# A change to a kernel

A Trainium2 kernel in raw Bass. Each change is traced through the code before it is run; then its result is given, and at the end why.

## The inputs

From the reference program:

~~~python
D_MODEL = 1024
BATCH = 1
SEQ = 256
DEPTH = 2
DEC_BATCH = 8
DEC_SEQ = 4
PAST_LEN = 1024
PAGE_SIZE = 128
N_EVEN = (DEPTH + 1) // 2
N_ODD = DEPTH // 2
H_A = 8
D_A = 64
Q_BLOCK = 128
MIX_A = H_A * D_A
H_B = 4
DK_B = 128
DV_B = 128
CONV_W = 4
DELTA_CHUNK = 64
CONV_DIM = H_B * (2 * DK_B + DV_B)
MIX_B = H_B * DV_B
MIX_EVEN = MIX_A + MIX_B
EVEN_WIDTHS = (MIX_A, MIX_A, MIX_A, H_A, CONV_DIM, H_B, H_B, MIX_B)
EVEN_PROJ = MIX_A * 3 + H_A + CONV_DIM + 2 * H_B + MIX_B
D_C = 2 * D_MODEL
H_C = 8
GD_C = D_C // H_C
CHUNK_C = 128
N_GROUPS = 4
EXPERTS_PER_GROUP = 8
N_EXPERTS = N_GROUPS * EXPERTS_PER_GROUP
TOP_K_INNER = 2
D_EXPERT = 256
EPS = 1e-6
kernel_name = 'fox_deltanet_gmlp_hmoe_step'
~~~

The reference program's inputs, by name, type and shape:

~~~text
x_prompt: float32 [1, 256, 1024]
x_sample: float32 [8, 4, 1024]
cache_k: float32 [1, 80, 128, 8, 64]
cache_v: float32 [1, 80, 128, 8, 64]
cache_logf: float32 [1, 80, 128, 8]
state_delta: float32 [1, 8, 4, 128, 128]
state_conv: float32 [1, 8, 3, 1536]
page_table: int32 [8, 8]
norm_mix: float32 [2, 1024]
norm_ffn: float32 [2, 1024]
norm_final: float32 [1024]
w_in_even: float32 [1, 1024, 3600]
w_out_even: float32 [1, 1024, 1024]
fox_forget_bias: float32 [1, 8]
dn_conv_w: float32 [1, 4, 1536]
dn_a_log: float32 [1, 4]
dn_dt_bias: float32 [1, 4]
dn_norm_w: float32 [1, 128]
w_in_odd: float32 [1, 1024, 4096]
gm_ln_w: float32 [1, 2048]
gm_ln_b: float32 [1, 2048]
gm_spatial_w: float32 [1, 8, 128, 128]
gm_spatial_b: float32 [1, 8, 128]
w_out_odd: float32 [1, 2048, 1024]
moe_router_group: float32 [2, 1024, 4]
moe_router_expert: float32 [2, 1024, 32]
moe_w_gate: float32 [2, 32, 1024, 256]
moe_w_up: float32 [2, 32, 1024, 256]
moe_w_down: float32 [2, 32, 256, 1024]
~~~

## The kernel

This version passes the check below. Parts that the changes do not touch are left out, as marked.

~~~python
from contextlib import ExitStack
import concourse.bass as bass
from concourse import mybir
F32 = mybir.dt.float32
I32 = mybir.dt.int32
ALU = mybir.AluOpType
ACT = mybir.ActivationFunctionType
AX = mybir.AxisListType
P = 128
D = 1024
KD = D // P
TP, NB, QS = 256, 8, 4
# ... lines 13 to 19 left out
HB, DB = 4, 128
# ... lines 21 to 26 left out
NE = NG * EG
# ... lines 28 to 40 left out
MSLOTS, RSLOTS = 3 * QE, 20
# ... lines 42 to 49 left out
SEMS = """x_loaded small_loaded rest_loaded pagetab_loaded ss_done rms_done h_ready hT_ps hT_dve hT_act
# ... lines 51 to 57 left out
 dl_o_ps dl_o dl_osq dl_oss_ps dl_mixed dl_vexp dl_su_ps dl_su dl_st_out
  x_new ws_loaded ws_ps ws_done   gm_v_ps gm_v gm_u_ps gm_u gm_sum gm_sq
 gm_m_ps gm_m up_home rr_rows gm_o_ps rl_ps rl_sb rt_e4x rank_ps flag_ready meta_rdy
 p_rdy p_chain pw_rdy spb_ps spb_ev g_ps xgd xga gu_ps silu act t_ps at_ev dn_ps y_ev o_ps xadd
 hot_ps hot_act side_dve wd_half wd_last part_loaded part_ps
 rr_done  out_misc s0_stored dve_chain act_chain pool_chain """.split()
class Named(dict):
    __getattr__ = dict.__getitem__
def build(nc, t):
    ctx = ExitStack()
    with ctx:
# ... lines 69 to 71 left out
        s_w = [ctx.enter_context(nc.semaphore(f"w_slot{i}")) for i in range(RSLOTS)]
# ... lines 73 to 78 left out
        arena = sb("arena", [P, RSLOTS * UNIT + 1441])
        ring = arena[:, 0:RSLOTS * UNIT].rearrange("p (s n) -> p s n", s=RSLOTS)
# ... lines 81 to 169 left out
        S0 = wk(0, NB * HB, P)
# ... lines 171 to 208 left out
        M = (RSLOTS - SLOTS) * UNIT
# ... lines 210 to 222 left out
        homes = [(cst[:, 512:1536], 4), (work[:, M + 384:M + 1408], 4), (lfp[:, :, :, :].rearrange("p a b c -> p (a b c)"), 2),
# ... lines 224 to 228 left out
        for tile_, n_pieces in homes:
            for piece in range(n_pieces):
                HOMES.append((len(HOMES) // KD, len(HOMES) % KD, tile_[:, DE * piece:DE * (piece + 1)], tile_, piece, n_pieces))
# ... lines 232 to 291 left out
        in_slot = [[w for p, w in enumerate(SEQ) if p % RSLOTS == sl and p not in (QE, QE + 1)] for sl in range(RSLOTS)]
        def place(what):
            sl = SEQ.index(what) % RSLOTS
# ... lines 295 to 315 left out
        def wait_moe(eng, layer, r, u):
            if isinstance(r, int) and u in AT_HOME:
                eng.wait_ge(s.up_home, 16 * len(homes) * (layer + 1))
            elif isinstance(r, int):
                wait_first(eng, layer, ("unit", u))
                if RSLOTS <= u < RSLOTS + QE:
# ... lines 322 to 380 left out
        def kt_count(n):
            return sum(kt_by_act(a) == kt_by_act(n) for a in range(n + 1))
        def decay_cols(i, w):
            return ps[0:TOK[i][1], 3, 16 * w + 4 * i:16 * w + 4 * i + 4]
        def row_bank_of(j):
            return (3, 4, 7, 4, 3, 4)[j]
        HOT_BANK = (5, 6, 7, 2)
        def row_bank(k):
            return 5 + k % 3
        block = ctx.enter_context(nc.Block())
        @block.sync
        def _(sp):
            for i, (r0, n) in enumerate(TOK):
                src = t["x_prompt"][0, r0:r0 + n, :] if i < 2 else t["x_sample"].rearrange("b q d -> (b q) d")
                sp.dma_start(x[0:n, i, :], src).then_inc(s.x_loaded, 16)
            small = [
                (cwr[0:48, :], t["dn_conv_w"][0].rearrange("w (c p) -> (w c) p", p=P)),
                (scin[0:24, :], t["state_conv"][0].rearrange("b w c -> (b w) c")),
                (biasrow[:, 0:8], t["fox_forget_bias"][0:1, :].partition_broadcast(P)),
                (biasrow[:, 8:12], t["dn_dt_bias"][0:1, :].partition_broadcast(P)),
                (alog, t["dn_a_log"][0:1, :].partition_broadcast(P)),
                (onw, t["dn_norm_w"][0].rearrange("(p o) -> p o", o=1)),
            ]
            assert len(small) + 2 == SMALL
            for dst, src in small:
                sp.dma_start(dst, src).then_inc(s.small_loaded, 16)
            def load(sl, src):
                sp.dma_start(ring[:, sl, :].rearrange("p (a b) -> p a b", a=src.shape[1]) if len(src.shape) == 3
                             else ring[:, sl, :], src).then_inc(s_w[sl], 16)
            def even_used(u):
                if u < 14:
                    sp.wait_ge(s.proj_ps, 2 * (u + 1))
                elif u < 17:
                    sp.wait_ge(s.w_used, u - 13)
                else:
                    sp.wait_ge(s.gm_o_ps, 5)
            def odd_used(j):
                if j < 8:
                    sp.wait_ge(s.gm_v_ps, v_no("s0" if j < 4 else "s1"))
                elif j < 16:
                    sp.wait_ge(s.gm_u_ps, 2 * (j - 8) + 2)
                elif j < 23:
                    sp.wait_ge(s.w_used, 3 + j - 15)
                else:
                    sp.wait_ge(s.gm_o_ps, 10)
            def place_of(u, r=0):
                q, j = u // MSLOTS, u % MSLOTS
                if j >= 2 * QE:
                    return QE * q + j - 2 * QE
                return QE * q + [w for w in range(QE) if u in (gate_no(r, q, w), up_no(r, q, w))][0]
            def moe_load(layer, r, u, which=None):
                j = u % MSLOTS
                e = place_of(u, r)
                gates = [gate_no(r, u // MSLOTS, w) for w in range(QE)]
                m = WD if j >= 2 * QE else WG if u in gates else WU
                w = m[layer, e:e + 1] if which is None else m[layer, bass.ds(which, 1)]
                load(moe_slot(r, u), w.rearrange("e (p k) f -> p (e k f)", p=P))
            def down_cols(layer, u, which, part):
                sl, cs = moe_slot(0, u), DOWN_COLS[part]
                sp.dma_start(ring[:, sl, :].rearrange("p (c d) -> p c d", c=FT)[:, :, cs],
                             WD[layer, bass.ds(which, 1)].rearrange("e (p c) d -> p (e c) d", p=P)[:, :, cs])\
                    .then_inc((s_w[sl], s.wd_half, s.wd_last)[part], 16)
            def up_half(layer, u, which, hf):
                sl, cs = moe_slot(0, u), slice(UNIT // 2 * hf, UNIT // 2 * (hf + 1))
                sp.dma_start(ring[:, sl, cs], WU[layer, bass.ds(which, 1)].rearrange("e (p k) f -> p (e k f)", p=P)[:, cs])\
                    .then_inc(s.part_loaded if hf else s_w[sl], 16)
            def first_free(layer, u):
                old = u - RSLOTS
                q, j = old // MSLOTS, old % MSLOTS
                if old in [gate_no(0, 0, w) for w in range(QE)]:
                    sp.wait_ge(s.part_ps, 6 * layer + 4)
                elif j < 2 * QE:
                    sp.wait_ge(s.gu_ps, past(layer, 0, NQ, q + 1))
                else:
                    sp.wait_ge(s.dn_ps, past(layer, 0, NQ, q + 1))
                if place_of(old) == X_EXPERT:
                    sp.wait_ge(s.hot_ps, 4 * layer + (2 if j < 2 * QE else 3))
            def round_free(layer, r, u):
                q, j = u // MSLOTS, u % MSLOTS
                if j == 0:
# ... lines 461 to 470 stand in the diff
                        c0 = KD * e + k0 - at
                        sp.dma_start(tile_[:, DE * c0:DE * (c0 + k1 - k0)],
                                     WU[layer, e:e + 1].rearrange("e (p k) f -> p (e k f)", p=P)[:, DE * k0:DE * k1])\
                            .then_inc(s.up_home, 16)
            def fill_even():
                def over_weights(*us):
                    for u in us:
                        even_used(EVEN_UNITS - SLOTS + (u - EVEN_UNITS) % SLOTS)
                        moe_load(0, 0, in_slot[u][0][1])
                over_weights(2, 3, 4, 5)
                sp.wait_ge(s.dl_oss_ps, 1)
# ... lines 482 to 500 stand in the diff
                        odd_used(ODD_UNITS - SLOTS + u)
                        moe_load(1, 0, in_slot[u][0][1])
                sp.wait_ge(s.gm_sum, 6)
                for u in (14, 15):
                    moe_load(1, 0, u)
                over_weights(0)
                sp.wait_ge(s.gm_m, mix_no(NU - 1) + 1)
                for u in (11, 12, 13, 16):
                    moe_load(1, 0, u)
                sp.wait_ge(s.out_misc, 16 * 13)
                for u in (8, 9, 10):
                    moe_load(1, 0, u)
                over_weights(1, 2, 3)
                moe_load(1, 0, 17)
                over_weights(4, 5, 6, 7)
# ... lines 516 to 522 stand in the diff
                m = WD if j >= 2 * QE else WG if u in gates else WU
                sl, cs = moe_slot(0, u), slice(UNIT // 4 * qr, UNIT // 4 * (qr + 1))
                sp.dma_start(ring[:, sl, cs], m[layer, e:e + 1].rearrange("e (p k) f -> p (e k f)", p=P)[:, cs])\
                    .then_inc(s_w[sl] if qr == 3 else s.part_loaded, 16)
            def first_loads(layer):
                for qr in range(3):
                    sp.wait_ge(s.part_ps, 6 * layer + 1 + qr)
                    for u in range(RSLOTS, RSLOTS + QE):
                        refill_quarter(layer, u, qr)
                for u in range(RSLOTS, RSLOTS + QE):
                    first_free(layer, u)
                    refill_quarter(layer, u, 3)
                for u in range(RSLOTS + QE + len(AT_HOME), MOE_UNITS):
                    if u == MSLOTS * X_TURN + len(AT_HOME):
                        sp.wait_ge(s.flag_ready, layer + 1)
                    which = None
                    if u >= MSLOTS * X_TURN:
                        which = sp.value_load(perm[0:1, place_of(u):place_of(u) + 1], min_val=0, max_val=NE - 1)
                    first_free(layer, u)
                    if u < MOE_UNITS - 2 * QE:
                        moe_load(layer, 0, u, which)
                    elif u < MOE_UNITS - QE:
                        up_half(layer, u, which, 0)
                    else:
                        if u == MOE_UNITS - QE:
                            for v in range(MOE_UNITS - 2 * QE, MOE_UNITS - QE):
                                up_half(layer, v, sp.value_load(perm[0:1, place_of(v):place_of(v) + 1], min_val=0,
                                                                max_val=NE - 1), 1)
                        down_cols(layer, u, which, 0)
                for part in (1, 2):
                    for u in range(MOE_UNITS - QE, MOE_UNITS):
                        down_cols(layer, u, sp.value_load(perm[0:1, place_of(u):place_of(u) + 1], min_val=0, max_val=NE - 1),
                                  part)
            def odd_load(j):
                load(oslot(j), odd_src[j])
            def odd_first(r):
                sp.wait_ge(s.gu_ps, past(0, r, NQ, NQ))
                for j in range(SLOTS):
                    odd_load(j)
            def final_weights(r):
                sp.wait_ge(s.gu_ps, past(1, r, NQ, NQ))
                sp.dma_start(nfw, t["norm_final"].rearrange("(o d) -> o d", o=1).partition_broadcast(P))\
                    .then_inc(s.ws_loaded, 16)
            for u in range(SLOTS):
                load(u, even_src[u])
            rest = [(nw[:, 1, :], t["norm_ffn"][0].rearrange("(p k) -> p k", k=KD)),
                    (nw[:, 2, :], t["norm_mix"][1].rearrange("(p k) -> p k", k=KD)),
                    (nw[:, 3, :], t["norm_ffn"][1].rearrange("(p k) -> p k", k=KD))]
            for l in range(2):
                rest.append((wr[:, l, :, 0:NG], t["moe_router_group"][l].rearrange("(p k) g -> p k g", k=KD)))
                rest.append((wr[:, l, :, NG:NG + NE], t["moe_router_expert"][l].rearrange("(p k) g -> p k g", k=KD)))
            assert len(rest) == REST
            for dst, src in rest:
                sp.dma_start(dst, src).then_inc(s.rest_loaded, 16)
            for u in range(SLOTS, 14):
                even_used(u - SLOTS)
                load(u % SLOTS, even_src[u])
            sp.wait_ge(s.pagetab_loaded, 16)
            ck = t["cache_k"][0]
            pages = {}
            def page_no(t, bl):
                n = (4 * (t // NPAGE) + bl) * NPAGE + t % NPAGE
                return sp.value_load(ptab[0:1, n:n + 1], min_val=0, max_val=ck.shape[0] - 1)
            def k_batch(t):
                if t == 2:
                    sp.wait_ge(s.conv_raw, NCT)
                    sp.wait_ge(s.cs27, 2)
                elif t == 3:
                    sp.wait_ge(s.dl_ss_ps, 1)
                elif t > 3:
                    sp.wait_ge(s.kt_ps, 4 * (t - 4) + 4)
                for bl in range(4):
                    page = pages[t, bl] if (t, bl) in pages else page_no(t, bl)
                    sp.dma_start(kbuf[t % 4][bl:P:4].rearrange("p j c -> p (j c)"), ck[bass.ds(page, 1)]
                                 .rearrange("a (p j) h d -> (a p) (j h d)", j=4)).then_inc(s_k[t % 4], 16)
            for t_ in range(2 * NPAGE):
                if t_ == 4:
                    for t1 in range(4, 16):
                        for bl in range(4):
                            pages[t1, bl] = page_no(t1, bl)
# ... lines 603 to 608 left out
            sp.dma_start(S0[:, :, :], t["state_delta"][0].rearrange("b h k v -> k (b h) v")).then_inc(s.s0_loaded, 16)
            for layer in range(2):
# ... lines 611 to 615 left out
                with sp.If(more(sp, layer) > 0):
                    with sp.Fori(1, ROUNDS) as r:
                        for u in range(MOE_UNITS):
                            round_free(layer, r, u)
                            moe_load(layer, r, u)
# ... lines 621 to 646 left out
            for j, i in enumerate(ROWS_FIRST):
# ... lines 648 to 650 left out
                sp.dma_start(dst, htok[0:m, i, :]).then_inc(s.out_misc, 16)
            sp.wait_ge(s.out_misc, 16 * 16)
# ... lines 653 to 750 left out
        def _(pe):
# ... lines 752 to 819 left out
            def small_sums():
                pe.wait_ge(s.fz_copied, 4)
                for i, (r0, m) in enumerate(TOK):
# ... lines 823 to 1140 left out
            for i, (r0, m) in enumerate(TOK):
# ... lines 1142 to 1150 left out
            def from_states():
                for w in range(2):
                    for b in range(NB):
                        for h in range(HB):
                            last = mm(ps[TS * h:TS * (h + 1), 5 - w, 0:P], wqz[:, 2 * h + w, TS * b:TS * (b + 1)],
                                      S0[:, HB * b + h, :], start=b == 0, stop=b == NB - 1)
# ... lines 1157 to 1191 left out
            def state_change(j):
                q, h = j // HB, j % HB
                if j >= 2:
                    pe.wait_ge(s.dl_su, j - 1)
# ... lines 1196 to 1208 left out
            pe.wait_ge(s.dl_mixed, 3)
# ... lines 1210 to 1213 left out
            pe.wait_ge(s.dl_mixed, HB)
# ... lines 1215 to 1222 left out
            def moe(layer, n):
                pe.wait_ge(s.x_new, 3 * n - 1)
                for k in range(EARLY):
                    transpose_k(n, k, ROWS_FIRST[0:2])
                pe.wait_ge(s.x_new, 3 * n)
# ... lines 1228 to 1236 left out
                last.then_inc(s.rl_ps, 1)
# ... lines 1238 to 1240 left out
                last.then_inc(s.rl_ps, 1)
# ... lines 1242 to 1255 left out
                def round_(r, part, ask=None):
# ... lines 1257 to 1314 left out
                    def spread():
                        pe.wait_ge(s.meta_rdy, 2 * layer + 2)
                        rows_taken(1)
                        for a, src in enumerate((sp1, sp2, w1, w2)):
# ... lines 1319 to 1398 left out
                    def hot_in():
                        pe.wait_ge(s.side_dve, 4 * layer + 1)
                        rows_taken(X_TURN)
                        for i, (r0, m) in enumerate(TOK):
# ... lines 1403 to 1537 left out
            for ev in V_ORDER:
# ... lines 1539 to 1550 left out
                if ev == V_ORDER[1]:
                    pe.wait_ge(s.rr_rows, 1)
                    for i, (r0, m) in enumerate(TOK):
# ... lines 1554 to 1632 left out
        def _(act):
# ... lines 1634 to 1661 left out
            def norm_stats(n_):
                for j, i in enumerate(ROWS_FIRST):
                    act.wait_ge(s.x_new, 3 * (n_ - 1) + j + 1)
# ... lines 1665 to 1674 left out
            for j, i in enumerate(ROWS_FIRST):
# ... lines 1676 to 1723 left out
            def store_rows(i):
                r0, m = TOK[i]
                for nm, src in (("k", ktok), ("v", vtok)):
# ... lines 1727 to 1730 left out
                    act.dma_start(dst, src[0:m, i, :]).then_inc(s.out_misc, 16)
                dst = t["logf_prompt"][0, 0, r0:r0 + m] if i < 2 else t["logf_sample"][0].rearrange("b l h -> (b l) h")
                act.dma_start(dst, lf[0:m, i, :]).then_inc(s.out_misc, 16)
# ... lines 1734 to 1758 left out
            act.wait_ge(s.cst_done, 1)
            act.dma_start(t["conv_sample"][0].rearrange("b w c -> (b w) c"), cst[0:24, :]).then_inc(s.out_misc, 16)
            act.dma_start(t["conv_prompt"][0, 0], cst[24:27, :]).then_inc(s.out_misc, 16)
            def k_tile(m):
                act.wait_ge(s.kt_ps, m + 1)
                if m == 4:
                    act.wait_ge(s.out_misc, 16 * 11)
                if m >= 8 and m % 4 == 0:
                    act.wait_ge(s.kpage_free, m // 4 - 1)
                A_(kpT[m // 4 % 2][:, m % 4].rearrange("p c (b a) -> p c a b", b=4),
                   ps[:, kt_bank(m), :].rearrange("p (c a b) -> p c a b", c=NPAIR, b=4), ACT.Copy).then_inc(s.kt_act, 1)
            for grp in range(2):
                for m in range(36 * grp, 32 * grp + 32, 2):
                    k_tile(m)
                act.wait_ge(s.sa_max, grp + 1)
                for q in range(2):
                    A_(sS[:, 512 * q:512 * (q + 1)].rearrange("p (j a g) -> p j g a", j=4, g=4),
                       ps[:, q, :].rearrange("p (j g a) -> p j g a", j=4, g=4), ACT.Exp, bias=pmax[:, 16 + grp:17 + grp],
                       accum_out=psx[:, 3 * grp + q:3 * grp + q + 1]).then_inc(s.sa_exp, 1)
                A_(sS[:, 1024:1056], ps[:, 2, 0:TS], ACT.Exp, bias=pmax[:, 16 + grp:17 + grp],
                   accum_out=psx[:, 3 * grp + 2:3 * grp + 3]).then_inc(s.sa_exp, 1)
                act.wait_ge(s.sa_pt_ps, grp + 1)
                ch(A_(sPT[:, 0:8, :], ps[:, 5:7, :].rearrange("p a (b c) -> p (a b) c", c=P), ACT.Copy))
                A_(sPT[0:TS, 8, :], ps[0:TS, 7, 0:P], ACT.Copy).then_inc(s.sa_pt, 1)
            for i in range(3):
                m = TOK[i][1]
                act.wait_ge(s.dl_R_ps, i + 1)
                src = ps[:, i, :].rearrange("p (h c) -> p h c", h=HB)[:, :, 0:m]
                A_(eR[:, i, :, 0:m], src, ACT.Exp).then_inc(s.dl_eR, 1)
            act.wait_ge(s.dl_cols, 1)
            ch(A_(egc, gcc, ACT.Exp))
            A_(kdc, kdc, ACT.Exp).then_inc(s.dl_cols, 1)
            for i in range(3):
                m = TOK[i][1]
                act.wait_ge(s.dl_dt, 4 * (i + 1))
                A_(dDT[0:m, i, :, 0:m], dDT[0:m, i, :, 0:m], ACT.Exp).then_inc(s.act_ln, 1)
            def rows_copied(j):
                i, m = j // 2, TOK[j // 2][1]
                act.wait_ge(s.dl_tok_ps, j + 1)
                A_((ktok if j % 2 == 0 else vtok)[0:m, i, :], ps[0:m, row_bank_of(j), :], ACT.Copy).then_inc(s.dl_tok, 1)
            rows_copied(3)
            act.wait_ge(s.sa_o_ps, 4)
            for e in range(2):
                dst = mixT[64 * e:64 * e + 64, 0:NPAIR, TP + 16:TP + 32].rearrange("p c (b q) -> p c b q", b=4)
                for c in range(NPAIR):
                    src = ps[64 * e:64 * e + 64, 5, P * c:P * (c + 1)].rearrange("p (b j) -> p b j", b=4)
                    last = A_(dst[:, c], src[:, :, 8 * c + 4 * e:8 * c + 4 * e + 4], ACT.Copy)
                last.then_inc(s.sa_o, 1)
            rows_copied(4)
            rows_copied(5)
            act.wait_ge(s.dl_tok, 6)
            act.wait_ge(s.dl_scaled, 1)
            for i in range(3):
                m = TOK[i][1]
                for h in range(HB):
                    A_(kbe[0:m, i, h, :], kdt[0:m, i, h, :], ACT.Copy, scale=bex[0:m, i, h:h + 1])
                    A_(vb[0:m, i, h, :], vb[0:m, i, h, :], ACT.Copy, scale=beta[0:m, i, h:h + 1])
            act.wait_ge(s.dl_cols, 2)
            for i in range(3):
                m = TOK[i][1]
                for h in range(HB):
                    last = A_(kdt[:, i, h, :] if i < 2 else k4[TS * h:TS * (h + 1), :], kdt[0:m, i, h, :], ACT.Copy,
                              scale=kdc[0:m, i, h:h + 1])
            last.then_inc(s.dl_scaled, 1)
            for i in range(3):
                act.wait_ge(s.dl_w_ps, i + 1)
                src = ps[:, 2 * i + 1, :].rearrange("p (h c) -> p h c", h=HB)
                if i < 2:
                    A_(wkT[:, i], src, ACT.Copy).then_inc(s.dl_w, 1)
                else:
                    act.wait_ge(s.pool_chain, consts_made + 3)
                    A_(wqd[:, :, 0, :, 0:QS], src[:, :, 0:TS].rearrange("p h (b q) -> p h b q", q=QS), ACT.Copy).then_inc(s.dl_w, 1)
            act.wait_ge(s.dl_s_ps, 2)
            A_(q4, ps[:, 4, 0:P], ACT.Copy).then_inc(s.dl_w, 1)
            for h in range(HB):
                act.wait_ge(s.dl_o_ps, h + 1)
                A_(oT[:, h, :], ps[:, 6 + h % 2, 0:T], ACT.Copy).then_inc(s.dl_o, 1)
            act.wait_ge(s.dl_o, HB)
            A_(osq[:, :, :], oT[:, :, :], ACT.Square).then_inc(s.dl_osq, 1)
            act.wait_ge(s.dl_oss_ps, 1)
# ... lines 1839 to 1846 stand in the diff
                A_(lgT[0:36, 0:T], ps[0:36, 4, 0:T], ACT.Copy).then_inc(s.rl_sb, 1)
                for i in (2, 0, 1):
                    scale_rows(n_, i)
                act.wait_ge(s.rt_e4x, 2 * layer + 2)
                A_(e5, d5, ACT.Exp).then_inc(s.rl_sb, 1)
                def round_(r, part, ask=None):
                    first = isinstance(r, int)
                    def W(sm_, per, n):
                        act.wait_ge(sm_, past(layer, r, per, n))
                    def rows_in(q):
                        if first and q == 1:
                            act.wait_ge(s.meta_rdy, 2 * layer + 2)
                        for k in range(1, KD, 2):
                            W(s.g_ps, KD * NQ, KD * q + k + 1)
                            w = P + EC if first and q == X_TURN else P
                            A_(xgT[q % 2][:, k, 0:w], ps[:, row_bank(k), 0:w], ACT.Copy, scale=nw[:, n_, k:k + 1])\
                                .then_inc(s.xga, 1)
                    def turn(q):
                        if q == NQ - 2:
                            rows_in(q + 1)
                        W(s.gu_ps, NQ, q + 1)
                        if q:
                            W(s.act, NQ, q)
                        A_(sg, ps[:, q % 2, 0:DE], ACT.Silu).then_inc(s.silu, 1)
                        if first and q == X_TURN:
                            act.wait_ge(s.hot_ps, 4 * layer + 2)
                            A_(hot_sg, ps[:, (X_TURN + 1) % 2, 0:DE // QE], ACT.Silu).then_inc(s.hot_act, 1)
                        W(s.t_ps, NQ, q + 1)
                        A_(avT, ps[:, 2, 0:FT * P].rearrange("p (f c) -> p f c", f=FT), ACT.Copy)\
                            .then_inc(s.at_ev, 1)
                        if q < NQ - 2:
                            rows_in(q + 1)
                        if first and q == NQ - 1:
                            act.wait_ge(s.part_ps, 6 * layer + 5)
                        else:
                            W(s.dn_ps, NQ, q + 1)
                        A_(ysb[0], ps[:, 3, :], ACT.Copy).then_inc(s.y_ev, 1)
                        if first and q == NQ - 1:
                            W(s.dn_ps, NQ, q + 1)
                            A_(y_cols(slice(768, 1024)), ps[:, 2, 0:QC], ACT.Copy).then_inc(s.y_ev, 1)
                        if first and q == 0:
                            for a in (0, 2):
                                act.wait_ge(s.spb_ps, 4 * layer + a + 1)
                                A_(spb[:, a, :], ps[:, (5, 6, 7, 2)[a], 0:T], ACT.Copy).then_inc(s.spb_ev, 1)
                        if first and q == X_TURN - 1:
                            act.wait_ge(s.hot_ps, 4 * layer + 1)
                            A_(hot_pT, ps[:, 7, 0:T], ACT.Copy).then_inc(s.hot_act, 1)
                        if first and q == X_TURN:
                            act.wait_ge(s.hot_ps, 4 * layer + 3)
                            A_(hot_y, ps[:, 7, 0:QC], ACT.Copy).then_inc(s.hot_act, 1)
                    if part == "turns":
                        rows_in(0)
                        for q in range(SPLIT):
                            turn(q)
                            if ask and q == SPLIT - 2:
                                ask()
                    else:
                        for q in range(SPLIT, NQ):
                            turn(q)
                def opening(ready):
                    A_(fz1[:, 0:1], epsb, ACT.Sqrt)
                    for j, i in enumerate(ROWS_FIRST):
                        ready(j)
                        if layer == 0 and j == 2:
                            for k in range(1, KD, 2):
                                hT_odd(2, k)
                        square(n_ + 1, i)
                        if layer == 1:
                            root(4, j + 1, i, i + 1)
                    if layer == 0:
                        root(2, 3, 0, 3)
                again = []
                round_(0, "turns", lambda: again.append(more(act, layer)))
                with act.If(again[0] > 0):
                    round_(0, "end")
                    with act.Fori(1, ROUNDS) as r:
                        round_(r, "turns")
                        round_(r, "end")
                    opening(lambda j: act.wait_ge(s.x_new, 6 * layer + 6))
                with act.Else():
# ... lines 1927 to 1949 left out
            for c in range(NU):
# ... lines 1951 to 1961 left out
                if c == NU // 2:
                    act.wait_ge(s.gm_sum, 6)
                    act.dma_start(t["chunk_v"][0].rearrange("b l c -> (b l) c"), vrow[0:TS, 2, :]).then_inc(s.out_misc, 16)
# ... lines 1965 to 1967 left out
        def _(dve):
# ... lines 1969 to 1997 left out
            for j, i in enumerate(ROWS_FIRST):
# ... lines 1999 to 2022 left out
            for i, (r0, m) in enumerate(TOK):
# ... lines 2024 to 2122 left out
            def k_tile(m):
                dve.wait_ge(s.kt_ps, m + 1)
                if m == 5:
                    dve.wait_ge(s.out_misc, 16 * 11)
# ... lines 2127 to 2275 left out
            S04 = S0.rearrange("p (b h) e -> p b h e", h=HB)
# ... lines 2277 to 2286 left out
            for h in range(HB):
                dve.wait_ge(s.dl_oss_ps, 2 + h)
                V.tensor_tensor(mixT[:, 4 + h, :], gT[:, h, :], ps[:, (5, 6, 7, 5)[h], 0:T], ALU.mult).then_inc(s.dl_mixed, 1)
            for j in range(8):
                q, h = j // HB, j % HB
                dve.wait_ge(s.dl_su_ps, j + 1)
                V.tensor_tensor(S04[:, 4 * q:4 * q + 4, h, :], S04[:, 4 * q:4 * q + 4, h, :],
                                ps[:, 6 + j % 2, :].rearrange("p (b e) -> p b e", b=4), ALU.add).then_inc(s.dl_su, 1)
            def add_out(n):
# ... lines 2296 to 2299 left out
                last.then_inc(s.x_new, 1)
                for b in range(4):
# ... lines 2302 to 2304 left out
                    if b % 2:
                        last.then_inc(s.x_new, 1)
            add_out(0)
            def moe(layer, n_):
                hT_even(n_)
                dve.wait_ge(s.out_misc, 16 * 12)
# ... lines 2311 to 2316 left out
                dve.wait_ge(s.rl_ps, 2 * layer + 2)
# ... lines 2318 to 2341 left out
                for i, (r0, m) in enumerate(TOK):
# ... lines 2343 to 2389 left out
                def round_(r, part, ask=None):
# ... lines 2391 to 2445 left out
                    def hot_places():
                        ch(V.tensor_scalar(hot_code, code[:, 0:EC], hcd, None, ALU.add))
                        for i, (r0, m) in enumerate(TOK):
# ... lines 2449 to 2452 left out
                        for i, (r0, m) in enumerate(TOK):
# ... lines 2454 to 2456 left out
                        for i, (r0, m) in enumerate(TOK):
# ... lines 2458 to 2460 left out
                        for i, (r0, m) in enumerate(TOK):
# ... lines 2462 to 2542 left out
                def opening():
# ... lines 2544 to 2546 left out
                    else:
                        dve.wait_ge(s.ws_loaded, 80)
                        for j, i in enumerate(ROWS_FIRST):
# ... lines 2550 to 2556 left out
                with dve.If(again[0] > 0):
# ... lines 2558 to 2563 left out
                    V.memset(cwc[:, 0:1], 0.0).then_inc(s.x_new, 3)
                    opening()
                with dve.Else():
                    round_(0, "end")
                    V.memset(cwc[:, 0:1], 0.0).then_inc(s.x_new, 3)
# ... lines 2569 to 2572 left out
            for i, (r0, m) in enumerate(TOK):
# ... lines 2574 to 2592 left out
            for i, (r0, m) in enumerate(TOK):
# ... lines 2594 to 2599 left out
            for i, (r0, m) in enumerate(TOK):
# ... lines 2601 to 2630 left out
OUTS = [("y_prompt", (1, TP, D)), ("y_sample", (NB, QS, D)), ("k_prompt", (1, 1, TP, HA, DA)),
        ("v_prompt", (1, 1, TP, HA, DA)), ("logf_prompt", (1, 1, TP, HA)), ("delta_prompt", (1, 1, HB, DB, DB)),
        ("conv_prompt", (1, 1, CW - 1, NCT * P)), ("k_sample", (1, NB, QS, HA, DA)), ("v_sample", (1, NB, QS, HA, DA)),
        ("logf_sample", (1, NB, QS, HA)), ("delta_sample", (1, NB, HB, DB, DB)),
# ... lines 2635 to 2650 left out
~~~

## The check

Each version is built for the chip and then run in the instruction-level simulator with its race detector on. The run must end, and the outputs must be finite and agree with the reference within bounds. A version can fail by a data race, a semaphore race, a deadlock, NaN or inf, wrong values, a read of memory that it has not written, or a refusal by the build. The simulator fills memory that was never written with NaN and refuses most reads of bytes that still belong to an earlier tile.

## Change 1, to the kernel above

~~~diff
--- before.py
+++ after.py
@@ -461,10 +461,9 @@
                     sp.wait_ge(s.gu_ps, past(layer, r, NQ, q))
                 if j == 2 * QE or u == 0:
                     sp.wait_ge(s.dn_ps, past(layer, r, NQ, q))
-            def homes_load(layer):
-                for i, (tile_, n_pieces) in enumerate(homes):
-                    if i == len(homes) - 1:
-                        sp.wait_ge(s.rl_ps, 2 * layer + 1)
+            def homes_load(layer, which):
+                for i in which:
+                    tile_, n_pieces = homes[i]
                     at = sum(n for _, n in homes[:i])
                     for e in range(at // KD, (at + n_pieces - 1) // KD + 1):
                         k0, k1 = max(at - KD * e, 0), min(at + n_pieces - KD * e, KD)
@@ -482,19 +481,23 @@
                 sp.wait_ge(s.dl_vexp, NB)
                 for u in (14, 15, 16, 17):
                     moe_load(0, 0, u)
-                over_weights(6, 7, 0)
+                over_weights(6, 7)
+                sp.wait_ge(s.dl_mixed, HB)
+                sp.wait_ge(s.out_misc, 16 * 12)
+                for u in range(18, RSLOTS):
+                    moe_load(0, 0, u)
+                homes_load(0, range(len(homes) - 1))
+                over_weights(0)
                 sp.wait_ge(s.dl_su, 8)
                 for u in (10, 11, 12, 13):
                     moe_load(0, 0, u)
+                sp.wait_ge(s.s0_stored, 16)
+                moe_load(0, 0, 8)
                 over_weights(1)
-                sp.wait_ge(s.x_new, 3)
-                sp.wait_ge(s.out_misc, 16 * 12)
-                for u in range(18, RSLOTS):
-                    moe_load(0, 0, u)
-                sp.wait_ge(s.s0_stored, 16)
-                for u in (8, 9):
-                    moe_load(0, 0, u)
-                homes_load(0)
+                sp.wait_ge(s.s0_stored, 32)
+                moe_load(0, 0, 9)
+                sp.wait_ge(s.rl_ps, 1)
+                homes_load(0, range(len(homes) - 1, len(homes)))
             def fill_odd():
                 def over_weights(*us):
                     for u in us:
@@ -516,7 +519,7 @@
                 sp.wait_ge(s.x_new, 9)
                 for u in range(18, RSLOTS):
                     moe_load(1, 0, u)
-                homes_load(1)
+                homes_load(1, range(len(homes)))
             def refill_quarter(layer, u, qr):
                 q, j, e = u // MSLOTS, u % MSLOTS, place_of(u)
                 gates = [gate_no(0, q, w) for w in range(QE)]
@@ -1839,8 +1842,10 @@
             A_(osr[:, :], ps[:, 6, 0:T], ACT.Sqrt, scale=1.0 / DB, bias=epsb).then_inc(s.dl_rms, 1)
             act.wait_ge(s.dl_st_out, 1)
             act.dma_start(t["delta_prompt"][0, 0].rearrange("h k v -> k h v"), Sp[:, 1]).then_inc(s.out_misc, 16)
-            act.wait_ge(s.dl_su, 8)
-            act.dma_start(t["delta_sample"][0].rearrange("b h k v -> k (b h) v"), S0[:, :, :]).then_inc(s.s0_stored, 16)
+            for q in range(2):
+                act.wait_ge(s.dl_su, HB * (q + 1))
+                act.dma_start(t["delta_sample"][0, 4 * q:4 * q + 4].rearrange("b h k v -> k (b h) v"),
+                              S0[:, 4 * HB * q:4 * HB * (q + 1), :]).then_inc(s.s0_stored, 16)
             def moe(layer, n_):
                 norm_stats(n_)
                 act.wait_ge(s.rl_ps, 2 * layer + 1)
~~~

### Trace

1. The hunks, in order.
- `homes_load(layer, which)`: takes the home indices; the inner wait on `s.rl_ps` is gone. Touches the home tiles and `s.up_home`.
- `fill_even`: units 18 and up and all homes but the last move ahead of `over_weights(0)`, behind `dl_mixed >= HB` and `out_misc >= 192`. The wait `x_new >= 3` goes. Unit 8 loads after `s0_stored >= 16`, unit 9 after `s0_stored >= 32`. The last home follows `rl_ps >= 1`.
- `fill_odd`: `homes_load(1, range(len(homes)))`, with no `rl_ps` wait inside.
- ACT: the one store of `S0` becomes two, each adding 16 to `s.s0_stored`, behind `dl_su` at 4 and 8.

2. Sizes. `KD = D // P` = 8, a home piece has `DE` columns, `DE * 4` matches `cst[:, 512:1536]`, so `DE` = 256. An expert's gate or up matrix is 8 * 256 = 2048 columns per partition, so `UNIT` is 2048. `even_used(EVEN_UNITS - SLOTS + (u - EVEN_UNITS) % SLOTS)` over u = 0..7 and the branches up to 17 fit `SLOTS` = 8 and `EVEN_UNITS` = 18. The arena has `RSLOTS * UNIT + 1441` = 40960 + 1441 columns. `M = (RSLOTS - SLOTS) * UNIT` = 24576, and the home `work[:, M + 384:M + 1408]` fits inside that tail if `work` begins at slot 8.

3. Where `S0` lies. `S0 = wk(0, NB * HB, P)` takes 8 * 4 * 128 = 4096 columns from offset 0 of work: two units, slots 8 and 9. The old text, `wait_ge(s.s0_stored, 16)` followed by loads of 8 and 9, agrees with this. Batches 0..3 are (b h) rows 0..15, 2048 columns, slot 8. Batches 4..7 are rows 16..31, slot 9. The definition of `wk` is left out, but the new division into two stores and two waits has exactly this shape.

4. Are the new store operands legal? q = 0: source `S0[:, 0:16, :]` is [128, 16, 128]; destination `delta_sample[0, 0:4]` rearranged to k (b h) v is [128, 16, 128]. q = 1: `S0[:, 16:32, :]` and batches 4..7, the same shape. Together they cover the 32 matrices once each. The shapes close.

5. Does each store read finished data? DVE runs `for j in range(8)` with q = j // 4, updating `S04[:, 4*q:4*q+4, h, :]` and then incrementing `dl_su`. j = 0..3 changes batches 0..3 only; at `dl_su` = 4 all four heads of that half are final. ACT waits `HB * (0 + 1)` = 4 and then issues store 0. j = 4..7 writes only the other half, so it does not overlap store 0's source. At 8, store 1 is issued. Both reads are ordered behind their writers.

6. What does `s0_stored` do over time? ACT: wait 4, issue store 0 (+16), wait 8, issue store 1 (+16). Nothing on ACT waits for store 0 to finish before store 1 is issued. If DVE's last four adds end soon after the fourth, store 0 is still moving when store 1 goes out. The Trainium skill's DMA page puts a roughly 2 us fixed completion cost on a DMA, and each store here also carries 1 MiB (128 * 2048 * 4 bytes), several microseconds at the rates given.

7. Can SP's `wait_ge(s.s0_stored, 16)` be met by other increments than store 0's? Before it, SP passes `wait_ge(s.dl_su, 8)` and issues 10..13. So SP reaches the wait when `dl_su` is already 8, which is exactly ACT's condition for store 1. Nothing holds store 1 back until SP has seen 16. The two stores can be in flight together on one semaphore.
The Trainium skill's DMA page says that a DMA's increment of 16 is made of single increments by up to 16 engines that finish independently, and that with two DMAs in flight on one semaphore a wait for the first's total can pass before the first has landed. Store 0 may have given 12 and store 1 four: the sum is 16 and the wait passes. A common issuing queue does not repair it, since completion is not FIFO per issuing engine.

8. Might the per-engine strong write restore the order? Each engine's +1 lands after earlier writes of that same engine, so engine 3's increment for store 1 follows engine 3's part of store 0. It says nothing about engine 9's part of store 0. With both stores on 16 engines, four engines can each have supplied two increments while others have supplied none. The suspicion stands: the value 16 does not identify store 0.

9. What follows the early pass? `moe_load(0, 0, 8)` overwrites slot 8 while store 0 may still be reading batches 0..3 from it. So a data hazard on `S0` also hangs on this same ambiguous wait; the wait itself is the root. The later `wait_ge(s.s0_stored, 32)` needs both stores in full and is sound for unit 9.

10. Do counts on shared semaphores elsewhere in the printed code have the same shape? `out_misc` at 16 * 11 covers nine stores from `store_rows` and two of the convolution state, all issued before the twelfth: ACT's own `k_tile(4)` waits for 176 before ACT goes on to `delta_prompt`. At 16 * 12 the only further increment is `delta_prompt`; the thirteenth, `chunk_v`, comes in layer 1 after DVE's `moe` passed `out_misc >= 192`. In layer 0 those waits are at the total of everything that can have been issued. The new wait at 16 of 32 is not.

11. Moved loads. Units 18 and 19 are columns 20480..24575 of work, and the homes include `cst[:, 512:1536]` and the tail. The wait `x_new >= 3` no longer protects them; `dl_mixed >= 4` and `out_misc >= 192` do. `cst`'s stores, the conv rows, are within the first eleven of `out_misc`. The remaining residents of these regions, and their last readers, are in left-out lines, so this point stays open. `up_home` still receives the same number of increments before any wait for its total.

12. Can the new order deadlock? SP waits `dl_mixed >= 4`: DVE increments it after `dl_oss_ps` reaches 5. `out_misc` 192 needs ACT's `dl_st_out` wait, placed before the new store loop. `s0_stored` needs only `dl_su`. `rl_ps >= 1` was required inside `homes_load(0)` before, with units 8 and 9 ahead of it, as now. None of the printed producers waits on one of the moved loads. No cycle appears.

13. `fill_odd`: the last home formerly waited `rl_ps >= 2 * layer + 1` = 3. Now `x_new >= 9` is the last wait that stands before all homes. `moe` in PE waits `x_new` at `3 * n`, which for the second expert layer (n = 3) is 9, and only later increments `rl_ps`. So SP may write the last home before the router's product of layer 1. Which tile is last in `homes` is left out, so whether a reader remains there cannot be settled.

14. Weighing. The fault closed by printed lines is the `s0_stored >= 16` wait: two unordered DMAs increment the semaphore, and either's increments can meet it. It is reached in layer 0, before the doubtful home load of layer 1. The possible hazards of steps 11 and 13 depend on unseen tiles, and rank below. The forecast is a semaphore race on `s0_stored`, with a data race as the alternative.

Verdict before the run: it fails with a semaphore race (chance of passing: 10 in 100).

### Result

The version failed with a semaphore race.

~~~text
SemaphoreRace: SP (I-1046) waits for semaphore $226 s0_stored >= 16, which can be met by Activation (I-14290) (incremented it to 16) and also by Activation (I-14292) (incremented it to 32): on hardware the wait may pass after either.
~~~

## Trying a fix

Step 7 found this fault: I-14290 and I-14292 are ACT's two stores, both free to be in flight when SP (I-1046) waits for `s0_stored >= 16`. The second can be ordered behind the first's full count; one ACT wait does that and needs no new semaphore.

~~~diff
--- before.py
+++ after.py
@@ -1845,4 +1845,6 @@
             for q in range(2):
                 act.wait_ge(s.dl_su, HB * (q + 1))
+                if q:
+                    act.wait_ge(s.s0_stored, 16)
                 act.dma_start(t["delta_sample"][0, 4 * q:4 * q + 4].rearrange("b h k v -> k (b h) v"),
                               S0[:, 4 * HB * q:4 * HB * (q + 1), :]).then_inc(s.s0_stored, 16)
~~~

Store 1's increments now come after the 16 that SP's first wait counts, so only store 0 can meet that wait; 32 still needs both. Store 0 depends on `dl_su` alone, so no cycle is added. The risk is a hidden data race: the early home loads and the last home of layer 1, now without its `rl_ps` wait, rest on left-out tiles. That risk is real but has no printed proof. Chance of passing: 72 in 100.

The patched version passed the check.

The run confirms that the ordered stores pass, with `homes_load(1, range(len(homes)))` kept; it was not run on a chip. The patch cures the fault and gives up the overlap of the two stores; a second semaphore would have kept it.

"Store 0 depends on `dl_su` alone" is false: ACT also passes `act.wait_ge(s.dl_st_out, 1)` first. That wait stood before the store in the kernel above too, and the patched run ended, so it makes no cycle.

## Why change 1 failed

The rule is on the Trainium skill's DMA page: a DMA's 16 is made of increments from engines that finish independently, so a wait for the first DMA's total does not show that it has landed while a second one may be in flight together with it on the same semaphore. Before the change one store fed `s0_stored`, and 16 was its full count.

A chip can be harmed too: SP may load unit 8 over the half of `S0` that store 0 still reads, where the slots are as step 3 infers.

The trace in hindsight. Steps 6 to 8 decided it, and they hold.

Step 12 says "`s0_stored` needs only `dl_su`". That is false: both stores also stand behind ACT's `act.wait_ge(s.dl_st_out, 1)`.

Step 3 (`wk`), step 11 and step 13 rested on left-out lines. The patched version keeps the moved loads and `homes_load(1, range(len(homes)))`, so in the simulator the doubts of steps 11 and 13 and the deadlock question of step 12 close; for the chip the first two stay open.

To carry over. When several DMAs add to one semaphore and a consumer waits for a partial total, check that each DMA which the wait does not count is ordered after that wait or after the increments that it counts.
